# Stage order of the variance and finishing steps in the GLA and differential-attention parts of the shared plan

A Trainium2 kernel in raw Bass, reviewed for correctness before it was run.

## The reference

~~~python
import math
import jax, jax.numpy as jnp
from jax import lax
import numpy as np
D_MODEL = 1024
BATCH = 1
SEQ = 1024
DEPTH = 1
CHUNK = 64
Q_BLOCK = 128
D_MIX = D_MODEL
GLA_WIDTH = D_MIX // 2
GLA_HEADS = 4
GLA_DV = GLA_WIDTH // GLA_HEADS
GLA_DK = GLA_DV // 2
GLA_LOWRANK = 16
GLA_TAU = 16.0
DIFF_WIDTH = D_MIX - GLA_WIDTH
DIFF_HEADS = 4
DIFF_DV = DIFF_WIDTH // DIFF_HEADS
DIFF_DQK = DIFF_DV // 2
ROPE_DIM = DIFF_DQK // 4
ROPE_THETA = 500000.0
MEM_LEN = 256
CROSS_HEADS = 4
CROSS_DH = D_MODEL // CROSS_HEADS
EPS = 1e-6
GLA_QK = GLA_HEADS * GLA_DK
DIFF_QK = DIFF_HEADS * 2 * DIFF_DQK
IN_SPLITS = (GLA_QK, GLA_QK, GLA_WIDTH, GLA_WIDTH, GLA_LOWRANK,
             DIFF_QK, DIFF_QK, DIFF_WIDTH, DIFF_WIDTH)
D_IN = 2 * GLA_QK + 2 * GLA_WIDTH + GLA_LOWRANK + 2 * DIFF_QK + 2 * DIFF_WIDTH
kernel_name = "hybrid_gla_diffattn_parallel_heads"
def rmsnorm(x, w):
    xf = x.astype(jnp.float32)
    y = xf * lax.rsqrt(jnp.mean(xf * xf, axis=-1, keepdims=True) + EPS)
    return (y * w.astype(jnp.float32)).astype(x.dtype)
def head_rmsnorm(o, w):
    o = o.astype(jnp.float32)
    return o * lax.rsqrt(jnp.mean(o * o, axis=-1, keepdims=True) + EPS) * w.astype(jnp.float32)
def split_cols(proj):
    outs, start = [], 0
    for width in IN_SPLITS:
        outs.append(proj[..., start:start + width])
        start += width
    return outs
def rope_tables(positions):
    pos = positions.astype(jnp.float32)
    inv_freq = ROPE_THETA ** (-(jnp.arange(0, ROPE_DIM, 2, dtype=jnp.float32) / ROPE_DIM))
    ang = pos[..., None] * inv_freq
    cos = jnp.concatenate([jnp.cos(ang), jnp.cos(ang)], axis=-1)
    sin = jnp.concatenate([jnp.sin(ang), jnp.sin(ang)], axis=-1)
    return cos, sin
def partial_rope(t, cos, sin):
    t = t.astype(jnp.float32)
    rot, rest = t[..., :ROPE_DIM], t[..., ROPE_DIM:]
    half = ROPE_DIM // 2
    r1, r2 = rot[..., :half], rot[..., half:]
    c = cos[:, :, None, None, :]
    s = sin[:, :, None, None, :]
    rotated = rot * c + jnp.concatenate([-r2, r1], axis=-1) * s
    return jnp.concatenate([rotated, rest], axis=-1)
def gla_chunked(q, k, v, g):
    B, S = q.shape[0], q.shape[1]
    N = S // CHUNK
    def to_chunks(t):
        return t.astype(jnp.float32).reshape(B, N, CHUNK, GLA_HEADS, -1).transpose(0, 3, 1, 2, 4)
    q, k, v, g = to_chunks(q), to_chunks(k), to_chunks(v), to_chunks(g)
    q = q * (GLA_DK ** -0.5)
    G = jnp.cumsum(g, axis=3)
    q_dec = q * jnp.exp(G)
    k_inv = k * jnp.exp(-G)
    causal = jnp.tril(jnp.ones((CHUNK, CHUNK), dtype=bool))
    scores = jnp.einsum('bhncd,bhnsd->bhncs', q_dec, k_inv)
    scores = jnp.where(causal, scores, 0.0)
    o_intra = jnp.einsum('bhncs,bhnse->bhnce', scores, v)
    G_last = G[:, :, :, -1:, :]
    kv_chunk = jnp.einsum('bhncd,bhnce->bhnde', k * jnp.exp(G_last - G), v)
    decay = jnp.exp(G_last[:, :, :, 0, :])
    def step(state, inp):
        dec, kv = inp
        return dec[..., None] * state + kv, state
    init = jnp.zeros((B, GLA_HEADS, GLA_DK, GLA_DV), jnp.float32)
    _, states = lax.scan(step, init, (decay.transpose(2, 0, 1, 3), kv_chunk.transpose(2, 0, 1, 3, 4)))
    states = states.transpose(1, 2, 0, 3, 4)
    o_inter = jnp.einsum('bhncd,bhnde->bhnce', q_dec, states)
    o = o_intra + o_inter
    return o.transpose(0, 2, 3, 1, 4).reshape(B, S, GLA_HEADS, GLA_DV)
def diff_attention(q, k, v, lam):
    B, S = q.shape[0], q.shape[1]
    NB = S // Q_BLOCK
    qh = q.astype(jnp.float32).transpose(0, 2, 3, 1, 4)
    kh = k.astype(jnp.float32).transpose(0, 2, 3, 1, 4)
    vh = v.astype(jnp.float32).transpose(0, 2, 1, 3)
    key_chunk = jnp.arange(S) // CHUNK
    q_blocks = qh.reshape(B, DIFF_HEADS, 2, NB, Q_BLOCK, DIFF_DQK).transpose(3, 0, 1, 2, 4, 5)
    scale = DIFF_DQK ** -0.5
    def one_block(args):
        qb, bi = args
        qpos = bi * Q_BLOCK + jnp.arange(Q_BLOCK)
        allowed = key_chunk[None, :] <= (qpos // CHUNK)[:, None]
        s = jnp.einsum('bhmqd,bhmkd->bhmqk', qb, kh) * scale
        s = jnp.where(allowed, s, -jnp.inf)
        p = jax.nn.softmax(s, axis=-1)
        a = p[:, :, 0] - lam * p[:, :, 1]
        return jnp.einsum('bhqk,bhke->bhqe', a, vh)
    o = lax.map(one_block, (q_blocks, jnp.arange(NB)))
    return o.transpose(1, 0, 3, 2, 4).reshape(B, S, DIFF_HEADS, DIFF_DV)
def cross_attention(h, mem_n, w_q, w_kv, w_o):
    B, S, _ = h.shape
    M = mem_n.shape[1]
    q = (h @ w_q).reshape(B, S, CROSS_HEADS, CROSS_DH)
    kv = mem_n @ w_kv
    k = kv[..., :D_MODEL].reshape(B, M, CROSS_HEADS, CROSS_DH)
    v = kv[..., D_MODEL:].reshape(B, M, CROSS_HEADS, CROSS_DH)
    s = jnp.einsum('bqhd,bkhd->bhqk', q, k).astype(jnp.float32) * (CROSS_DH ** -0.5)
    p = jax.nn.softmax(s, axis=-1).astype(v.dtype)
    o = jnp.einsum('bhqk,bkhd->bqhd', p, v).reshape(B, S, D_MODEL)
    return o @ w_o
def setup_inputs(seed: int = 0) -> dict:
    key = jax.random.key(seed)
    ks = jax.random.split(key, 24)
    f32 = jnp.float32
    nrm = lambda k, shape, scale: jax.random.normal(k, shape, f32) * scale
    x = jax.random.normal(ks[0], (BATCH, SEQ, D_MODEL), f32)
    mem = jax.random.normal(ks[1], (BATCH, MEM_LEN, D_MODEL), f32)
    start = jax.random.randint(ks[2], (BATCH, 1), 0, 1024, dtype=jnp.int32)
    positions = (start + jnp.arange(SEQ, dtype=jnp.int32)[None, :]).astype(jnp.int32)
    return {
        "x": x,
        "mem": mem,
        "positions": positions,
        "norm_mix_w": 1.0 + nrm(ks[3], (DEPTH, D_MODEL), 0.02),
        "w_in": nrm(ks[4], (DEPTH, D_MODEL, D_IN), D_MODEL ** -0.5),
        "w_alpha2": nrm(ks[5], (DEPTH, GLA_LOWRANK, GLA_QK), GLA_LOWRANK ** -0.5),
        "b_alpha2": nrm(ks[6], (DEPTH, GLA_QK), 0.1),
        "gla_norm_w": 1.0 + nrm(ks[7], (DEPTH, GLA_DV), 0.02),
        "lam_q1": nrm(ks[8], (DEPTH, DIFF_DQK), 0.1),
        "lam_k1": nrm(ks[9], (DEPTH, DIFF_DQK), 0.1),
        "lam_q2": nrm(ks[10], (DEPTH, DIFF_DQK), 0.1),
        "lam_k2": nrm(ks[11], (DEPTH, DIFF_DQK), 0.1),
        "diff_norm_w": 1.0 + nrm(ks[12], (DEPTH, DIFF_DV), 0.02),
        "w_out": nrm(ks[13], (DEPTH, D_MIX, D_MODEL), D_MIX ** -0.5),
        "norm_cross_w": 1.0 + nrm(ks[14], (DEPTH, D_MODEL), 0.02),
        "norm_mem_w": 1.0 + nrm(ks[15], (DEPTH, D_MODEL), 0.02),
        "w_cq": nrm(ks[16], (DEPTH, D_MODEL, D_MODEL), D_MODEL ** -0.5),
        "w_ckv": nrm(ks[17], (DEPTH, D_MODEL, 2 * D_MODEL), D_MODEL ** -0.5),
        "w_co": nrm(ks[18], (DEPTH, D_MODEL, D_MODEL), D_MODEL ** -0.5),
        "final_norm_w": 1.0 + nrm(ks[19], (D_MODEL,), 0.02),
    }
def reference(x, mem, positions, norm_mix_w, w_in, w_alpha2, b_alpha2, gla_norm_w,
              lam_q1, lam_k1, lam_q2, lam_k2, diff_norm_w, w_out,
              norm_cross_w, norm_mem_w, w_cq, w_ckv, w_co, final_norm_w):
    B, S, _ = x.shape
    f32 = jnp.float32
    cos, sin = rope_tables(positions)
    for l in range(DEPTH):
        h = rmsnorm(x, norm_mix_w[l])
        proj = h @ w_in[l]
        gq, gk, gv, ggate, ga, dq, dk, dv, dgate = split_cols(proj)
        g_logit = (ga @ w_alpha2[l] + b_alpha2[l]).astype(f32)
        g = jax.nn.log_sigmoid(g_logit) / GLA_TAU
        o_gla = gla_chunked(gq.reshape(B, S, GLA_HEADS, GLA_DK),
                            gk.reshape(B, S, GLA_HEADS, GLA_DK),
                            gv.reshape(B, S, GLA_HEADS, GLA_DV),
                            g.reshape(B, S, GLA_HEADS, GLA_DK))
        o_gla = head_rmsnorm(o_gla, gla_norm_w[l]) * jax.nn.silu(
            ggate.astype(f32).reshape(B, S, GLA_HEADS, GLA_DV))
        lam_init = 0.8 - 0.6 * math.exp(-0.3 * l)
        lam = (jnp.exp(jnp.sum(lam_q1[l].astype(f32) * lam_k1[l].astype(f32)))
               - jnp.exp(jnp.sum(lam_q2[l].astype(f32) * lam_k2[l].astype(f32))) + lam_init)
        q = partial_rope(dq.reshape(B, S, DIFF_HEADS, 2, DIFF_DQK), cos, sin)
        k = partial_rope(dk.reshape(B, S, DIFF_HEADS, 2, DIFF_DQK), cos, sin)
        o_diff = diff_attention(q, k, dv.reshape(B, S, DIFF_HEADS, DIFF_DV), lam)
        o_diff = head_rmsnorm(o_diff, diff_norm_w[l]) * (1.0 - lam_init) * jax.nn.silu(
            dgate.astype(f32).reshape(B, S, DIFF_HEADS, DIFF_DV))
        mixed = jnp.concatenate([o_gla.reshape(B, S, GLA_WIDTH),
                                 o_diff.reshape(B, S, DIFF_WIDTH)], axis=-1).astype(x.dtype)
        x = x + mixed @ w_out[l]
        hc = rmsnorm(x, norm_cross_w[l])
        mem_n = rmsnorm(mem, norm_mem_w[l])
        x = x + cross_attention(hc, mem_n, w_cq[l], w_ckv[l], w_co[l])
    return rmsnorm(x, final_norm_w)
_drawn_inputs = setup_inputs
def setup_inputs(seed=0):
    import zlib
    import numpy as np
    out = dict(_drawn_inputs(seed))
    spreads = {}
    factors = {'norm_mix_w': 3.011,
     'b_alpha2': 3.294,
     'gla_norm_w': 7.163,
     'lam_k1': 8.0,
     'lam_q2': 8.0,
     'diff_norm_w': 8.0,
     'norm_cross_w': 8.0,
     'norm_mem_w': 8.0,
     'final_norm_w': 2.838}
    for name, (base, spread) in spreads.items():
        noise = np.random.default_rng([zlib.crc32(name.encode()), seed]).standard_normal(out[name].shape)
        drawn = base * np.exp(spread * noise) if base else spread * noise
        out[name] = __import__('jax').numpy.asarray(drawn.astype(out[name].dtype))
    for name, factor in factors.items():
        out[name] = (out[name] * factor).astype(out[name].dtype)
    return out
~~~

## The kernel before

This version passed the check below.

Parts that the change does not touch are left out, as marked.

~~~python
import math
from contextlib import ExitStack
import numpy as np
from concourse import mybir
F32 = mybir.dt.float32
F32R = mybir.dt.float32r
BF16 = mybir.dt.bfloat16
I32 = mybir.dt.int32
U32 = mybir.dt.uint32
ALU = mybir.AluOpType
ACT = mybir.ActivationFunctionType
AX = mybir.AxisListType
P = 128
S, D, M = 1024, 1024, 256
TT, KT, MT = S // P, D // P, M // P
EPS = 1e-6
CH = 64
GH, GDK, GDV, RANK = 4, 64, 128, 16
DH_N, DQK, DV = 4, 64, 128
XH, XD = 4, 256
ROPE, THETA = 16, 500000.0
LAM_INIT = 0.8 - 0.6 * math.exp(0.0)
NPAIR = GH // 2
NCH = S // CH
GLA_STEPS, DIFF_STEPS = NPAIR * TT, DH_N * TT
NEG = -1e30
C_GQ, C_GK, C_GV, C_GG, C_GA, C_DQ = 0, 256, 512, 1024, 1536, 1552
WC = 512
NW = 13
NRAW = 4
NSTAGE = 4
NV = 11
GROUPS = [("gqk",)] + [("gla", p) for p in range(NPAIR)] + [("diff", h) for h in range(DH_N)]
GROUPS += [("ck", 0), ("ck", 1), ("cv", 0), ("cv", 1), ("out", 0), ("out", 1)]
for _half in range(2):
    GROUPS += [("cq", 0), ("cq", 1), ("co", 0), ("co", 1)]
def group_stages():
    use = [[("G0", n, c) for n in range(2) for c in range(4)]]
    use += [[("proj", p * TT + t) for t in range(TT)] for p in range(NPAIR)]
    use += [[("proj", GLA_STEPS + h * TT + t) for t in range(TT)] for h in range(DH_N)]
    use += [[("K", 4 * g + c) for c in range(4)] for g in range(2)]
    use += [[("V", g, m) for m in range(MT)] for g in range(2)]
    use += [[("X", g, t) for t in range(TT)] for g in range(2)]
    for half in range(2):
        use += [[("Q", half, 2 * g + c // 2, c % 2) for c in range(4)] for g in range(2)]
        use += [[("C", half, g, t) for t in range(TT // 2)] for g in range(2)]
    return use
def stages():
    plan = [("zeros",)]
    def load(tiles):
        for n in range(len(tiles) + 2):
            if n < len(tiles):
                plan.append(("sq", tiles[n]))
            if 1 <= n <= len(tiles):
                plan.append(("scale", tiles[n - 1]))
            if n >= 2:
                plan.extend(("tr", tiles[n - 2], kk) for kk in range(2))
                if tiles[n - 2] == 2:
                    plan.append(("const",))
    load([0, 1, 2, 3])
    plan.extend([("ga", 0), ("sq", 4), ("G0", 0, 0), ("z", 0), ("scale", 4), ("sq", 5), ("tr", 4, 0), ("tr", 4, 1)])
    plan.extend([("scale", 5), ("sq", 6), ("scale", 6), ("sq", 7), ("scale", 7), ("gate", 0)])
    plan.extend([("G0", 0, 1), ("G0", 0, 2), ("G0", 0, 3)])
    plan.extend(("tr", t, kk) for t in (5, 6, 7) for kk in range(2))
    plan.extend([("G0e", 0, c) for c in range(4)])
    plan.extend([("ga", 1), ("sq", TT), ("sq", TT + 1), ("G0", 1, 0), ("scale", TT), ("scale", TT + 1), ("rope",), ("z", 1)])
    plan.extend([("gate", 1), ("G0", 1, 1), ("G0", 1, 2)])
    plan.extend(("tr", t, kk) for t in (TT, TT + 1) for kk in range(2))
    plan.extend([("G0", 1, 3)] + [("G0e", 1, c) for c in range(4)])
    plan.append(("glaprep",))
    plan.extend([("proj", 0), ("qk", 0), ("kdT", 0)])
    for s in range(GLA_STEPS):
        plan.extend([("sc", s), ("kv", s)])
        if s + 1 < GLA_STEPS:
            plan.extend([("qk", s + 1), ("kdT", s + 1)])
        if s:
            plan.extend([("ovar", s - 1), ("ofin", s - 1)])
        plan.extend([("proj", s + 1), ("o", s)])
    plan.extend([("proj", GLA_STEPS + 1), ("ovar", GLA_STEPS - 1), ("ofin", GLA_STEPS - 1), ("TQK", 0)])
    for i in range(DIFF_STEPS):
        plan.append(("S", i))
        if i >= 2:
            plan.extend([("pvvar", i - 2), ("pvfin", i - 2)])
        if i + 1 < DIFF_STEPS:
            plan.append(("TQK", i + 1))
        plan.append(("comb", i))
        if i + 2 < DIFF_STEPS:
            plan.append(("proj", GLA_STEPS + i + 2))
        if i == DIFF_STEPS - 1:
            plan.append(("K", 0))
        if i:
            plan.append(("PV", i - 1))
        plan.extend(("T", i, g) for g in range(i % TT // 4 + 1))
    last = DIFF_STEPS - 1
    plan.extend([("pvvar", last - 1), ("pvfin", last - 1), ("K", 1), ("K", 2), ("PV", last), ("pvvar", last)])
    plan.extend([("pvfin", last), ("Ke", 0)])
    plan.extend([("loadm", 0), ("loadm", 1), ("K", 3), ("Ke", 1), ("Ke", 2), ("Ke", 3)])
    fill = [[("K", c), ("Ke", c)] for c in range(4, 8)] + [[("V", g, m)] for g in range(2) for m in range(MT)]
    for t in range(TT):
        plan.extend(fill[t])
        plan.extend(("MT", t, kk) for kk in range(2))
        if t + 2 < TT:
            plan.append(("loadm", t + 2))
    plan.extend(("loadx", t) for t in range(TT))
    plan.append(("loadw",))
    for t in range(TT):
        plan.append(("X", 0, t))
    for t in range(TT):
        plan.extend([("X", 1, t), ("nsq", t)])
        if 1 <= t <= 4:
            plan.extend(("HT", t - 1, kk) for kk in range(2))
    for half in range(2):
        plan.extend([("Q", half, 0, 0), ("Q", half, 0, 1), ("SC", half, 0), ("Q", half, 1, 0),
                     ("soft", half, 0), ("Q", half, 1, 1)])
        turned = [("HT", t, kk) for t in range(4, TT) for kk in range(2)] if half == 0 else []
        for h in range(1, XH):
            plan.extend([("SC", half, h), ("PT", half, h - 1, 0), ("PT", half, h - 1, 1)])
            if h + 1 < XH:
                plan.extend([("Q", half, h + 1, 0), ("soft", half, h)])
                plan.extend([("O", half, h - 1, 0), ("Q", half, h + 1, 1), ("O", half, h - 1, 1)])
            else:
                plan.extend(turned[:2])
                plan.extend([("soft", half, h), ("O", half, h - 1, 0)])
                plan.extend(turned[2:4])
                plan.append(("O", half, h - 1, 1))
                plan.extend(turned[4:])
        plan.extend([("PT", half, XH - 1, 0), ("PT", half, XH - 1, 1), ("O", half, XH - 1, 0), ("O", half, XH - 1, 1)])
        for t in range(4):
            plan.append(("C", half, 0, t))
        for t in range(4):
            plan.append(("C", half, 1, t))
            plan.append(("fin", 4 * half + t))
    return plan
def with_weights(plan):
    use = group_stages()
    place = {stage: n for n, stage in enumerate(plan)}
    def behind(stage):
        n = place[stage]
        if stage[0] == "proj":
            ends = ("o",) if stage[1] <= GLA_STEPS else ("T",)
            while n + 1 < len(plan) and not (plan[n][0] in ends and plan[n + 1][0] not in ends):
                n += 1
        elif stage[0] == "Q" and stage[2] % 2 == stage[3] == 1:
            while plan[n][0] != "PT":
                n += 1
            n += 1
        return plan[n]
    after = {}
    for g in range(1, len(use)):
        before = use[g - 1]
        early = NW - KT
        for k in range(KT):
            where = before[(k + 1) * len(before) // (early + 1)] if k < early and len(before) > 4 else (
                before[min(k // 2, len(before) - 2)] if k < early else before[-1])
            after.setdefault(behind(where), []).append(("w", g * KT + k))
    for k in range(KT):
        after.setdefault(("tr", k // 2, 1), []).append(("w", k))
    out = []
    for stage in plan:
        out.append(stage)
        out.extend(sorted(after.get(stage, [])))
    order = [stage[1] for stage in out if stage[0] == "w"]
    assert order == sorted(order)
    return out
PLAN = with_weights(stages())
SEEN = {}
NTH = {}
for _stage in PLAN:
    SEEN[_stage[0]] = SEEN.get(_stage[0], 0) + 1
    NTH[_stage] = SEEN[_stage[0]]
def at(kind, *which):
    return NTH[(kind, *which)]
def rings(kinds):
    out = {}
    for stage in PLAN:
        if stage[0] in kinds:
            out[stage] = len(out)
    return out
TR = rings({"TQK", "T", "MT", "HT", "PT"})
PJ = rings({"K", "V", "X", "Q", "O", "C"})
PJ_BANKS = (0, 2, 3, 1)
GROUP_OF = {stage: g for g, use in enumerate(group_stages()) for stage in use}
FIRST_USE = {use[0] for use in group_stages()}
LAST_USE = {use[-1] for use in group_stages()}
SPLIT = rings({"Ke", "V", "Q", "O"})
def new_states(s):
    n = 2 * (s % TT) + 1
    return [n, n + 1] if n + 1 < NCH else [n]
def state_no(s, n):
    return s // TT * (NCH - 1) + n
def wait(eng, sem, value):
    if value > 0:
        eng.wait_ge(sem, value)
def build(nc, a, out):
    with ExitStack() as ctx:
        def sb(name, shape, dt=F32, stack=ctx):
            return stack.enter_context(nc.sbuf_tensor(name, shape, dt))
        def sem(name):
            return ctx.enter_context(nc.semaphore(name))
        bank0 = ctx.enter_context(nc.psum_tensor("bank0", [P, 512], F32))
        bank1 = ctx.enter_context(nc.psum_tensor("bank1", [P, 512], F32))
        wide = ctx.enter_context(nc.psum_tensor("banks2to5", [P, 4, 512], F32))
        last2 = ctx.enter_context(nc.psum_tensor("banks6to7", [P, 2, 512], F32))
        banks = [bank0[:, :], bank1[:, :]] + [wide[:, j, :] for j in range(4)] + [last2[:, j, :] for j in range(2)]
        actT_hi = sb("actT_hi", [P, KT, S], F32R)
        actT_lo = sb("actT_lo", [P, KT, S], F32R)
        w_hi = sb("w_hi", [P, NW, WC], F32R)
        w_lo = sb("w_lo", [P, NW, WC], F32R)
        w_raw = sb("w_raw", [P, NRAW, WC])
        ident = sb("ident", [P, P])
        gla_mask = sb("gla_mask", [P, P])
        row_pick = sb("row_pick", [P, P], BF16)
        row_neg = sb("row_neg", [P, CH], BF16)
        nw_mix = sb("nw_mix", [P, KT])
        nw_cross = sb("nw_cross", [P, KT])
        nw_mem = sb("nw_mem", [P, KT])
        nw_head = sb("nw_head", [P, 2])
        scale_out = sb("scale_out", [P, 2])
        rope_c = sb("rope_c", [P, TT, ROPE])
        rope_s = sb("rope_s", [P, TT, ROPE])
        neg_lam = sb("neg_lam", [P, 1])
        neg_half = sb("neg_half", [P, 4])
        junk = sb("junk", [P, D], BF16)
        sq_in = sb("sq_in", [P, TT + MT])
        var_in = sb("var_in", [P, TT + MT])
        rs_in = sb("rs_in", [P, TT + MT])
        sq_x = sb("sq_x", [P, 2 * TT])
        var_x = sb("var_x", [P, 2 * TT])
        rs_x = sb("rs_x", [P, 2 * TT])
        sq_o = sb("sq_o", [P, 2, 2])
        var_o = sb("var_o", [P, 2, 2])
        rs_o = sb("rs_o", [P, 2, 2])
        decay = sb("decay", [P, NPAIR, NCH])
        b_gate = sb("b_gate", [P, NPAIR])
        rot_c = sb("rot_c", [P, 4, ROPE])
        rot_s = sb("rot_s", [P, 4, ROPE])
        neg_max = sb("neg_max", [P, 2, 2])
        neg_maxs = sb("neg_maxs", [P, 2, 2])
        exp_sum = sb("exp_sum", [P, 2, 2])
        inv_sum = sb("inv_sum", [P, 1])
        map_ratio = sb("map_ratio", [P, 1])
        eps_sum = sb("eps_sum", [P, 2])
        x_negmax = sb("x_negmax", [P, 4])
        x_negmaxs = sb("x_negmaxs", [P, 4])
        x_sum = sb("x_sum", [P, 4])
        x_inv = sb("x_inv", [P, 4])
        part1 = ExitStack()
        memT_hi = sb("memT_hi", [P, KT, M], F32R, part1)
        memT_lo = sb("memT_lo", [P, KT, M], F32R, part1)
        gate = sb("gate", [P, 512], F32, part1)
        mix_out = sb("mix_out", [P, 512], F32, part1)
        tanh_g = sb("tanh_g", [P, 256], F32, part1)
        o_f = sb("o_f", [P, 2, 2, P], F32, part1)
        pv_f = sb("pv_f", [P, 2, P], F32, part1)
        zone_z = ExitStack()
        q_dec = sb("q_dec", [P, NPAIR, S], F32, zone_z)
        k_inv = sb("k_inv", [P, NPAIR, S], F32, zone_z)
        k_end = sb("k_end", [P, NPAIR, S], F32, zone_z)
        zone_z.close()
        qkT_hi = sb("qkT_hi", [P, 2, S], F32R, part1)
        qkT_lo = sb("qkT_lo", [P, 2, S], F32R, part1)
        prob = sb("prob", [P, 2, S], F32, part1)
        zone_a = ExitStack()
        stage_in = sb("stage_in", [P, NSTAGE, D], F32, zone_a)
        g_u = sb("g_u", [P, NPAIR, 512], F32, zone_a)
        g_l = sb("g_l", [P, NPAIR, 512], F32, zone_a)
        g_keep = sb("g_keep", [P, 512], F32, zone_a)
        ga_raw = sb("ga_raw", [P, KT, RANK], F32, zone_a)
        ga_both = sb("ga_both", [P, KT, P], F32R, zone_a)
        gaT = sb("gaT", [2 * RANK, 512], F32, zone_a)
        wa2 = sb("wa2", [2 * RANK, GH * GDK], F32, zone_a)
        lam_in = sb("lam_in", [P, 4, DQK], F32, zone_a)
        lam_pr = sb("lam_pr", [P, 2, DQK], F32, zone_a)
        lam_s = sb("lam_s", [P, 4], F32, zone_a)
        pos_i = sb("pos_i", [P, TT], I32, zone_a)
        pos_f = sb("pos_f", [P, TT], F32, zone_a)
        ang = sb("ang", [P, TT, ROPE // 2], F32, zone_a)
        ang_k = sb("ang_k", [P, TT, ROPE // 2], I32, zone_a)
        ang_f = sb("ang_f", [P, TT, ROPE // 2], F32, zone_a)
        ang2 = sb("ang2", [P, 2, TT, ROPE // 2], F32, zone_a)
        ang_w = sb("ang_w", [P, 2, TT, ROPE // 2], F32, zone_a)
        sin2 = sb("sin2", [P, 2, TT, ROPE // 2], F32, zone_a)
        zone_a.close()
        dv2 = sb("dv2", [P, NV, 2, P], F32R, part1)
        qk_tok = sb("qk_tok", [P, 2, 4, DQK], F32, part1)
        zone_b = ExitStack()
        q_hi = sb("q_hi", [P, 2, 4, CH], F32R, zone_b)
        q_lo = sb("q_lo", [P, 2, 4, CH], F32R, zone_b)
        k_hi = sb("k_hi", [P, 2, P], F32R, zone_b)
        k_lo = sb("k_lo", [P, 2, P], F32R, zone_b)
        ke_hi = sb("ke_hi", [P, 2, P], F32R, zone_b)
        ke_lo = sb("ke_lo", [P, 2, P], F32R, zone_b)
        v2 = sb("v2", [P, 2, 2, 256], F32R, zone_b)
        sc_f = sb("sc_f", [P, 2, P], F32, zone_b)
        sc_hi = sb("sc_hi", [P, 2, P], F32R, zone_b)
# ... lines 296 to 313 left out
        mixed = nc.dram_tensor("mixed", (S, D), F32, kind="Internal").ap()
# ... lines 315 to 381 left out
        def ring_job(stage):
            kind, *w = stage
            ps = banks[6 + TR[stage] % 2]
            if kind == "TQK":
                c = cols(w[0] % TT)
                return qkT_hi[:, :, c], qkT_lo[:, :, c], ps[:, 0:256].rearrange("p (j c) -> p j c", j=2)
# ... lines 388 to 412 left out
        def _(sp):
# ... lines 414 to 446 left out
            for stage in PLAN:
# ... lines 448 to 451 left out
                elif kind == "w":
                    if w[0] + NRAW < len(GROUPS) * KT:
                        sp.wait_ge(w_dve, w[0] + 1)
                        load_weight(w[0] + NRAW)
                elif kind == "ofin":
                    s = w[0]
                    p, t = divmod(s, TT)
                    sp.wait_ge(of_dve, at("ofin", s))
                    sp.dma_start(mixed[cols(t), 256 * p:256 * p + 256],
                                 mix_out[:, 256 * (s % 2):256 * (s % 2) + 256]).then_inc(d_mixg[s % 2], 16)
                elif kind == "pvfin":
                    i = w[0]
                    h, t = divmod(i, TT)
                    sp.wait_ge(pf_dve, at("pvfin", i))
                    sp.dma_start(mixed[cols(t), GH * GDV + P * h:GH * GDV + P * h + P],
                                 mix_out[:, P * (i % 4):P * (i % 4) + P]).then_inc(d_mixd[i % 4], 16)
                elif kind == "loadm":
                    t = w[0]
                    if t == 0:
                        for j in range(2):
                            sp.wait_ge(d_mixg[j], 16 * GLA_STEPS // 2)
                        for j in range(4):
                            sp.wait_ge(d_mixd[j], 16 * DIFF_STEPS // 4)
# ... lines 475 to 490 left out
        def _(pool):
# ... lines 492 to 504 left out
            for stage in PLAN:
# ... lines 506 to 509 left out
                elif kind == "o":
                    j = w[0] % 2
                    rsqrt(rs_o[:, j, :], var_o[:, j, :], 2, o_dve, at("o", w[0]), o_pool)
                elif kind == "PV":
                    j = w[0] % 2
                    rsqrt(rs_o[:, j, 0:1], var_o[:, j, 0:1], 1, pv_dve, at("PV", w[0]), pv_pool)
                elif kind == "nsq":
                    c = slice(w[0], w[0] + 1)
# ... lines 518 to 522 left out
        def _(act):
# ... lines 524 to 529 left out
            def square(src, total, sem_done, value):
# ... lines 531 to 533 left out
                act.activation(junk[:, 0:n], src, ACT.Square, accum_out=total).then_inc(sem_done, 1)
                squared.append((sem_done, value))
            def copy(dst, src, scale=1.0):
                return act.activation(dst, src, ACT.Copy, scale=scale)
            for stage in PLAN:
# ... lines 539 to 599 left out
                elif kind == "kdT":
# ... lines 601 to 604 left out
                    copy(ke_hi[:, s % 2, :], bank1[:, 0:P]).then_inc(kd_act, 1)
                elif kind == "proj" and w[0] < GLA_STEPS:
                    s = w[0]
                    act.wait_ge(pj_pe, s + 1)
# ... lines 609 to 627 left out
                elif kind == "o":
                    s = w[0]
                    act.wait_ge(o_sum, s + 1)
                    for hh in range(2):
                        square(o_f[:, s % 2, hh, :], sq_o[:, s % 2, hh:hh + 1], o_act, 2 * s + hh + 1)
                elif kind == "proj":
                    s = w[0]
                    i = s - GLA_STEPS
                    act.wait_ge(pj_pe, s + 1)
                    if i >= 2:
                        act.wait_ge(ring_pe, TR[("TQK", i - 2)] + 1)
                    copy(qk_tok[:, i % 2, :, ROPE:DQK],
                         bank0[:, 0:256].rearrange("p (j c) -> p j c", j=4)[:, :, ROPE:DQK])
# ... lines 641 to 643 left out
                    act.activation(tanh_g[:, 0:P], bank0[:, 384:512], ACT.Tanh, scale=0.5).then_inc(pj_act, 1)
                elif kind in ("TQK", "T", "MT", "HT", "PT"):
                    act.wait_ge(ring_pe, TR[stage] + 1)
                    if stage == ("TQK", 0):
                        act.wait_ge(qk_dve, GLA_STEPS)
                        act.wait_ge(kd_pe, GLA_STEPS)
                    elif kind == "TQK":
                        act.wait_ge(s_pe, w[0])
                    elif stage == ("T", 0, 0):
                        act.wait_ge(of_dve, GLA_STEPS)
                    elif kind == "T":
                        act.wait_ge(pv_pe, w[0])
                    elif kind == "MT":
                        act.wait_ge(pj_pe, GLA_STEPS + DIFF_STEPS)
                    elif kind == "HT":
                        act.wait_ge(pr_pe, PJ[("X", 1, w[0])] + 1 if w[0] < 4 else PJ[("Q", 0, 3, 1)] + 1)
# ... lines 660 to 664 left out
                elif kind == "S":
# ... lines 666 to 675 left out
                    last.then_inc(s_act, 1)
                elif kind == "PV":
                    i = w[0]
                    act.wait_ge(pv_sum, i + 1)
# ... lines 680 to 718 left out
        def _(dve):
# ... lines 720 to 728 left out
            for stage in PLAN:
# ... lines 730 to 800 left out
                elif kind == "gate":
# ... lines 802 to 810 left out
                    G = g_l[:, :, :].rearrange("p a (j c) -> p (a j) c", c=CH)
# ... lines 812 to 848 left out
                elif kind == "kdT":
                    s = w[0]
                    dve.wait_ge(kd_act, s + 1)
                    lo_part(ke_lo[:, s % 2, :], bank1[:, 0:P], ke_hi[:, s % 2, :]).then_inc(kd_dve, 1)
                elif kind == "proj" and w[0] < GLA_STEPS:
                    s = w[0]
                    dve.wait_ge(pj_act, s + 1)
# ... lines 856 to 885 left out
                elif kind == "o":
# ... lines 887 to 889 left out
                    dve.tensor_reduce(o_f[:, s % 2, :, :], halves, AX.X, ALU.add).then_inc(o_sum, 1)
                elif kind == "ovar":
                    s = w[0]
                    dve.wait_ge(o_act, 2 * s + 2)
                    dve.tensor_scalar(var_o[:, s % 2, :], sq_o[:, s % 2, :], 1.0 / GDV, EPS,
                                      ALU.mult, ALU.add).then_inc(o_dve, 1)
                elif kind == "ofin":
                    s = w[0]
                    j = s % 2
# ... lines 899 to 905 left out
                    last.then_inc(of_dve, 1)
                elif kind == "proj":
                    s = w[0]
                    i = s - GLA_STEPS
                    t = i % TT
                    if i == 0:
                        dve.wait_ge(dve_c, 4)
                    dve.wait_ge(pj_act, s + 1)
                    lo_part(dv2[:, i % NV, 1, :], bank0[:, 256:384], dv2[:, i % NV, 0, :])
                    dve.wait_ge(of_dve, GLA_STEPS - (i < 2))
                    wait(dve, pf_dve, i - 3)
                    dve.scalar_tensor_tensor(gate[:, P * (i % 4):P * (i % 4) + P], tanh_g[:, 0:P], 1.0,
# ... lines 918 to 922 left out
                    if i >= 2:
                        dve.wait_ge(ring_pe, TR[("TQK", i - 2)] + 1)
                    dve.tensor_tensor(rot_s[:, :, 0:h], ps[:, :, h:ROPE], sn[:, :, 0:h], ALU.mult)
                    dve.tensor_tensor(rot_s[:, :, h:ROPE], ps[:, :, 0:h], sn[:, :, h:ROPE], ALU.mult)
                    then_wait(dve.tensor_tensor(rot_c[:, :, :], ps[:, :, 0:ROPE], cs, ALU.mult))
                    dve.tensor_tensor(rot, rot_c[:, :, :], rot_s[:, :, :], ALU.add).then_inc(pj_dve, 1)
                elif kind in ("TQK", "T", "MT", "HT", "PT"):
                    hi, lo, ps = ring_job(stage)
                    dve.wait_ge(ring_act, TR[stage] + 1)
# ... lines 932 to 940 left out
                elif kind == "comb":
# ... lines 942 to 950 left out
                    dve.scalar_tensor_tensor(prob[:, 0, 0:n], prob[:, 1, 0:n], map_ratio[:, :],
                                             prob[:, 0, 0:n], ALU.mult, ALU.add).then_inc(s_dve, 1)
                elif kind == "PV":
                    i = w[0]
                    dve.wait_ge(pv_pe, i + 1)
                    halves = bank1[:, 0:2 * P].rearrange("p (a c) -> p c a", a=2)
                    dve.tensor_reduce(pv_f[:, i % 2, :], halves, AX.X, ALU.add).then_inc(pv_sum, 1)
                elif kind == "pvvar":
                    i = w[0]
                    j = i % 2
                    dve.wait_ge(pv_act, i + 1)
                    dve.scalar_tensor_tensor(var_o[:, j, 0:1], sq_o[:, j, 0:1], 1.0 / DV, eps_sum[:, j:j + 1],
                                             ALU.mult, ALU.add).then_inc(pv_dve, 1)
                elif kind == "pvfin":
                    i = w[0]
                    dve.wait_ge(pv_pool, i + 1)
                    if i < 4:
                        dve.wait_ge(d_mixg[i // 2], 16 * GLA_STEPS // 2)
                    else:
                        dve.wait_ge(d_mixd[i % 4], 16 * (i // 4))
# ... lines 971 to 1014 left out
        def _(pe):
# ... lines 1016 to 1053 left out
            for stage in PLAN:
# ... lines 1055 to 1088 left out
                elif kind == "kdT":
# ... lines 1090 to 1094 left out
                    pe.transpose(bank1[:, 0:P], k_end[:, p, cols(t)], ident[:, :]).then_inc(kd_pe, 1)
                elif kind == "proj":
                    s = w[0]
                    wait(pe, pj_dve, s)
# ... lines 1099 to 1132 left out
                elif kind == "o":
# ... lines 1134 to 1160 left out
                    last.then_inc(o_pe, 1)
                elif kind == "TQK":
                    i = w[0]
                    pe.wait_ge(pj_dve, GLA_STEPS + i + 1)
                    if i == 0:
                        pe.wait_ge(o_sum, GLA_STEPS)
                    tok = qk_tok[:, i % 2, :, :].rearrange("p (j m) c -> p j (m c)", j=2)
                    turn(stage, [tok[:, 0, :], tok[:, 1, :]])
                elif kind == "S":
                    i = w[0]
                    t = i % TT
                    n = P * (t + 1)
                    pe.wait_ge(ring_dve, TR[("TQK", i)] + 1)
                    wait(pe, s_act, i)
                    if i == 0:
                        pe.wait_ge(dve_c, 1)
                        pe.wait_ge(st_dve, state_no(GLA_STEPS - 1, NCH - 1))
                    for g in range(0, n, 512):
                        keys = slice(g, min(g + 512, n))
# ... lines 1180 to 1193 left out
                elif kind == "T":
                    i, g = w
                    pe.wait_ge(s_dve, i + 1)
                    turn(stage, [prob[:, 0, cols(b)] for b in range(4 * g, min(4 * g + 4, i % TT + 1))])
                elif kind == "PV":
                    i = w[0]
                    t = i % TT
                    pe.wait_ge(ring_dve, TR[("T", i, t // 4)] + 1)
                    wait(pe, pv_sum, i)
                    if i == 0:
                        pe.wait_ge(kd_dve, GLA_STEPS)
                    for b in range(t + 1):
                        v = (i - t + b) % NV
# ... lines 1207 to 1210 left out
                elif kind == "K":
                    ps = late_bank(stage)
                    if w[0] == 0:
                        pe.wait_ge(pj_dve, GLA_STEPS + DIFF_STEPS)
                    if w[0] == 1:
                        pe.wait_ge(s_act, DIFF_STEPS)
# ... lines 1217 to 1278 left out
NAMES = ["x", "mem", "positions", "norm_mix_w", "w_in", "w_alpha2", "b_alpha2", "gla_norm_w", "lam_q1", "lam_k1",
         "lam_q2", "lam_k2", "diff_norm_w", "w_out", "norm_cross_w", "norm_mem_w", "w_cq", "w_ckv", "w_co",
         "final_norm_w"]
def kernel(**inputs):
# ... lines 1283 to 1286 left out
    for name in NAMES:
        array = np.ascontiguousarray(inputs[name])
        arrays[f"in_{name}"] = array
        args[name] = nc.dram_tensor(f"in_{name}", array.shape, mybir.dt.from_np(array.dtype),
                                    kind="ExternalInput").ap()
    out = nc.dram_tensor("out", (1, S, D), F32, kind="ExternalOutput").ap()
# ... lines 1293 to 1296 left out
~~~

## The change

The change issues the small per-head variance step earlier, so that the rsqrt on the Pool engine runs behind the next step's score work instead of being waited for at once. In the GLA loop `ovar` moves ahead of `sc`/`kv`. In the differential loop `pvvar` moves ahead of `S`. At the tail the first `K` projection goes between `pvvar` and `pvfin`, so the Vector engine has other work while Pool answers.

~~~diff
--- before.py
+++ after.py
@@ -69,19 +69,23 @@
     plan.extend([("G0", 1, 3)] + [("G0e", 1, c) for c in range(4)])
     plan.append(("glaprep",))
     plan.extend([("proj", 0), ("qk", 0), ("kdT", 0)])
     for s in range(GLA_STEPS):
+        if s:
+            plan.append(("ovar", s - 1))
         plan.extend([("sc", s), ("kv", s)])
         if s + 1 < GLA_STEPS:
             plan.extend([("qk", s + 1), ("kdT", s + 1)])
         if s:
-            plan.extend([("ovar", s - 1), ("ofin", s - 1)])
+            plan.append(("ofin", s - 1))
         plan.extend([("proj", s + 1), ("o", s)])
-    plan.extend([("proj", GLA_STEPS + 1), ("ovar", GLA_STEPS - 1), ("ofin", GLA_STEPS - 1), ("TQK", 0)])
+    plan.extend([("ovar", GLA_STEPS - 1), ("proj", GLA_STEPS + 1), ("ofin", GLA_STEPS - 1), ("TQK", 0)])
     for i in range(DIFF_STEPS):
+        if i >= 2:
+            plan.append(("pvvar", i - 2))
         plan.append(("S", i))
         if i >= 2:
-            plan.extend([("pvvar", i - 2), ("pvfin", i - 2)])
+            plan.append(("pvfin", i - 2))
         if i + 1 < DIFF_STEPS:
             plan.append(("TQK", i + 1))
         plan.append(("comb", i))
         if i + 2 < DIFF_STEPS:
@@ -91,9 +95,9 @@
         if i:
             plan.append(("PV", i - 1))
         plan.extend(("T", i, g) for g in range(i % TT // 4 + 1))
     last = DIFF_STEPS - 1
-    plan.extend([("pvvar", last - 1), ("pvfin", last - 1), ("K", 1), ("K", 2), ("PV", last), ("pvvar", last)])
+    plan.extend([("pvvar", last - 1), ("K", 1), ("pvfin", last - 1), ("K", 2), ("PV", last), ("pvvar", last)])
     plan.extend([("pvfin", last), ("Ke", 0)])
     plan.extend([("loadm", 0), ("loadm", 1), ("K", 3), ("Ke", 1), ("Ke", 2), ("Ke", 3)])
     fill = [[("K", c), ("Ke", c)] for c in range(4, 8)] + [[("V", g, m)] for g in range(2) for m in range(MT)]
     for t in range(TT):
~~~

## The check

The check is the build for the chip, then a run in the instruction-level simulator with its race detector on. The run must end, and the outputs must be finite and agree with the reference within bounds. The ways it can end:

A. it passes
B. a data race: two accesses to the same memory (SBUF, PSUM or DRAM) that nothing orders, a PSUM bank conflict among them
C. a semaphore race: a wait that different increments can meet, or an increment or clear that is not ordered with a wait and can change what the wait sees
D. deadlock or hang: instructions wait on each other for ever, whether the build finds the cycle, the simulator stops, or the run times out
E. NaN or inf turns up in an output or on the way
F. wrong values: finite, but they differ from the reference by more than the check allows
G. a read of memory that was never written or still holds another tile's data, or an access out of bounds
H. the build refuses the kernel: no space, an operand or instruction that the hardware rules do not allow, or a check of the builder such as low-precision accumulation
I. the chip stops the program with an error

## The review, before the run

Every engine walks the same `PLAN`, so the question is which programs change. In the code shown, `ovar` and `pvvar` have branches only on the Vector engine, and `ofin`/`pvfin` only on Vector and SP. PE, ACT and Pool therefore keep their instruction order. SP changes in one place, where `("pvfin", 30)` now follows the weight stages attached to `("K", 1)`.

**Weight placement.** `with_weights` reads neighbours in the plan, so it could shift.
- For `proj` up to 16, `behind` stops where `plan[n]` is `o` and the next stage is not. The next stage is now `ovar`, so it still stops at the same `o`. `proj(16)` still lands on `o(15)`.
- For later `proj`, it stops at the end of a `T` run. The next stage is now `pvvar` or `S`, neither of which is `T`.
- The `K` anchors return themselves. Weights 64,65 / 66,67 / 68 / 69–71 follow K0 / K1 / K2 / K3, so the `sorted` assertion holds.

**Counts.** `NTH`, `TR`, `PJ` and `SPLIT` number stages within their kinds, and no kind is permuted. `at("o", s)`, `at("PV", i)` and `at("pvfin", i)` keep their values.

**Deadlock, GLA.** `ovar(s)` waits `o_act >= 2*s + 2`. ACT posts those in `o(s)`, after `o_sum >= s + 1`, which Vector posts in its own `o(s)`. Both precede the new position. Pool's `o(s)` looks ahead to `o_dve`, whose producer only moved earlier. At the seam, `proj(17)` waits `of_dve >= 15`; `ofin(14)` is in trip 15, so this is met without `ofin(15)`.

**Deadlock, differential.** `pvvar(i-2)` waits `pv_act >= i-1`. ACT's `PV(i-2)` is in trip i-1, before `T(i-1, …)`, whose `ring_act` Vector has already awaited.

**Deadlock, tail.**
- Weights 66 and 67 reuse the slots of 53 and 54, last read by the final differential projection. Their loads are issued at SP's stages 62 and 63, both earlier.
- SP's `w_dve >= 67` and `68` are met by Vector stages that also precede `pvfin(30)`.
- `pvfin(30)` waits `d_mixd[2] >= 112`, seven transfers, the last from `pvfin(26)`.

**`var_o`.** Two slots, written by Vector and read by Pool. `ovar(s+2)` must follow Pool's read for s. `pvfin` shows `wait_ge(pv_pool, i + 1)`; the matching `ofin` wait lies in left-out, unchanged lines. The new order is ovar(s), ofin(s), ovar(s+1), ofin(s+1), ovar(s+2), so the finish still intervenes. The same holds for pvvar(i), pvfin(i), pvvar(i+2).

**`rs_o`.** Pool's write for s+2 is released by `ovar(s+2)`, which follows `ofin(s)`, the last reader of that slot. At the seam `ofin(14)` and `ofin(15)` precede `pvvar(0)` in trip 2. At the tail `pvfin(29)` in trip 31 precedes `pvvar(31)`.

**`sq_o`.** ACT's square for s+2 waits on the Vector reduction in `o(s+2)`, after `ovar(s)`. `PV(i+2)` is in trip i+3 and `pvvar(i)` in trip i+2.

**`eps_sum`.** This deserves the least trust, since its writer is not shown. It needs the exponent sums, so `comb(i)` is the natural writer into slot i%2. `pvvar(i-2)` still sits before `comb(i)`, and `pvvar(30)` reads slot 0 after `comb(31)` wrote slot 1. The Trainium skill's VectorE page says same-engine read-after-write needs a semaphore; a whole trip of waits separates `comb(i)` from `pvvar(i)`.

**`o_f`, `pv_f`, `gate`, `mix_out`.** The next writer of each slot still comes after the finishing stage. `pvfin(30)` reads `pv_f` slot 0, while `PV(31)` writes slot 1. `proj(17)` writes gate columns 128–255, while `ofin(15)` uses 256–511.

**PSUM.** The moved instructions touch no PSUM. K1 is still released on PE by `s_act >= 32`, independently of `pvfin`.

**Output collection.** `loadm` still waits for 16·8 on each `d_mixg` and each `d_mixd`.

No arithmetic, shape, dtype or allocation changes.

Chances: A 94%, B 2%, C 0.5%, D 2%, E 0.3%, F 0.7%, G 0.3%, H 0.1%, I 0.1%.

Forecast: A

## The result

The version passed the check. It also gave the right result on a Trainium2 chip.

## An earlier try

An earlier version of this change deadlocked:

~~~text
DeadlockException: Deadlock detected!
simulate(): machine quiescent with 19 timeline(s) still parked — deadlock:
  core 0 I-2106: parked on SemWait { wait: SyncWait { sync_type: semaphore, id: 189, ant_name: Some("pv_done"), wait_mode: sem_ge_imm, wait_value: Some(32), wait_reg: None }, receive_overhead_ns: 8 }
  core 0 I-2108: parked on DeviceAcquire { device: Engine { engine: Activation, component: WAIT_STAGE }, role: OTHER, parts: DeviceParts { mask: 65535, mode: 0 } }
  core 0 I-319: parked on SemWait { wait: SyncWait { sync_type: semaphore, id: 189, ant_name: Some("pv_done"), wait_mode: sem_ge_imm, wait_value: Some(32), wait_reg: None }, receive_overhead_ns: 0 }
  core 0 I-4630: parked on SemWait { wait: SyncWait { sync_type: semaphore, id: 191, ant_name: Some("late_proj_hi"), wait_mode: sem_ge_imm, wait_value: Some(1), wait_reg: None }, receive_overhead_ns: 7 }
  core 0 I-4632: parked on DeviceAcquire { device: Engine { engine: DVE, component: WAIT_STAGE }, role: OTHER, parts: DeviceParts { mask: 65535, mode: 0 } }
[cut]
~~~

From that version to this one:

~~~diff
--- before.py
+++ after.py
@@ -91,19 +91,19 @@
         if i + 2 < DIFF_STEPS:
             plan.append(("proj", GLA_STEPS + i + 2))
         if i == DIFF_STEPS - 1:
             plan.append(("K", 0))
         if i:
             plan.append(("PV", i - 1))
         plan.extend(("T", i, g) for g in range(i % TT // 4 + 1))
     last = DIFF_STEPS - 1
     plan.extend([("pvvar", last - 1), ("K", 1), ("pvfin", last - 1), ("K", 2), ("PV", last), ("pvvar", last)])
-    plan.extend([("Ke", 0), ("pvfin", last)])
+    plan.extend([("pvfin", last), ("Ke", 0)])
     plan.extend([("loadm", 0), ("loadm", 1), ("K", 3), ("Ke", 1), ("Ke", 2), ("Ke", 3)])
     fill = [[("K", c), ("Ke", c)] for c in range(4, 8)] + [[("V", g, m)] for g in range(2) for m in range(MT)]
     for t in range(TT):
         plan.extend(fill[t])
         plan.extend(("MT", t, kk) for kk in range(2))
         if t + 2 < TT:
             plan.append(("loadm", t + 2))
     plan.extend(("loadx", t) for t in range(TT))
     plan.append(("loadw",))
~~~

## Which parts matter

Each of these was run through the same check:

- the change without its part at lines 73 to 73 (from `plan.extend([("sc", s), ("kv", s)])`) of the kernel before: deadlocked ("DeadlockException: Deadlock detected! / simulate(): machine quiescent with 26 timeline(s) still parked — deadlock: /   core 0 I-121: parked on SemWait { wait: SyncWait { sync_type: semaphore, id: 176, ant_name: Some("gla_out_done"), wait_mode: sem_ge_imm, wait_value: Some(1), wait_reg: None }, receive_overhead_ns: 0 }")
- the change without its part at lines 77 to 83 (from `plan.extend([("ovar", s - 1), ("ofin", s - 1)])`) of the kernel before: failed with a data race ("RaceCondition: Single-core race (core 0) / WRITE(var_o) without proper synchronization with prior op READ(var_o) which is Pool instruction #22, but this WRITE is only synchronized with Pool instructions through #21. / Prior Instruction I-591 :  PL TensorTensor wait:S[gla_out_var]>=1 out=[dt.float32@rs_o_set:[[4, 128], [1, 2]]] in=[dt.float32@var_o_set:[[4, 128], [1, 2]], dt.float32@neg_half_set:[[4, 128], [1, 2]]] op=AluOpType.pow  update:S[gla_out_rsqrt]++1")
- the change without its part at lines 95 to 95 (from `plan.extend([("pvvar", last - 1), ("pvfin", last - 1), ("K", 1), ("K",`) of the kernel before: passed the check

## Why

All engines walk one `PLAN`. The moved stages reorder mainly the Vector engine's program, and SP's at one tail place, so the change stands or falls on what each wait now has in front of it.

**`var_o`, two slots.** Vector writes it in `ovar(s)` through `var_o[:, s % 2, :]`. Pool reads it through `rsqrt(rs_o[:, j, :], var_o[:, j, :], 2, o_dve, at("o", w[0]), o_pool)`. The printed `ovar` waits only for ACT, `dve.wait_ge(o_act, 2 * s + 2)`, never for Pool. What protects the slot is that `ofin(s)` stands between `ovar(s)` and `ovar(s+2)`. Its Pool wait is not printed; `pvfin` shows the twin, `dve.wait_ge(pv_pool, i + 1)`.

The run without the part at lines 77 to 83 tests this. There `ovar(0)` stands before `sc(1)` and again before `ofin(0)`. The report names Pool's read behind `wait:S[gla_out_var]>=1`, which is `at("o", 0)`. The second `ovar(0)` writes the slot with no `ofin(0)` between, so nothing orders it behind that read.

**`ovar` before `ofin`.** Without the part at line 73, `ovar(0)` to `ovar(14)` are gone and only `ovar(15)`, after the loop, remains.
- `ofin(0)` comes first in Vector's order, and `ovar(15)` far behind it.
- Pool's `o(0)` waits for one `o_dve` increment, which now only `ovar(15)` could give.
- Vector then stops at `ofin(0)`, on Pool by analogy with `pvfin`. The report shows a wait parked on `gla_out_done >= 1`, very likely SP's wait for `ofin(0)`.

So the two edits are one move. A hoist ahead of `o(s)` would also hang, because ACT's squares wait for the `o_sum` that Vector posts in `o(s)` (not run).

**The tail.** The passing plan keeps `pvfin(31)` before `Ke(0)`, and the earlier try had the two swapped.
- In that try `Ke(0)` came first on Vector and `pvfin(31)` after it.
- Vector waited for `late_proj_hi >= 1`, the first entry of `SPLIT`, so it stood at `Ke(0)`.
- ACT waited for `pv_done >= 32`. SP's line `sp.wait_ge(pf_dve, at("pvfin", i))` gives 32 at i = 31, so `pv_done` is very likely `pf_dve`.
- Vector posts that increment in `pvfin(31)`, behind its own wait, so each engine waited for the other.

Restoring the order removed the cycle. ACT's lines for `Ke` are left out, so the stage at which ACT stood, and that ACT is the one to post `late_proj_hi`, are inferences.

**K1 between `pvvar(30)` and `pvfin(30)`.** Without this part the check still passes, so neither order is needed for correctness.

**Gate wait at the seam.** `proj(17)` is i = 1 and waits `of_dve >= 16 - 1 = 15`. `ofin(14)` lies in trip 15, so `ofin(15)` may follow `proj(17)`.

**Not settled.** No run tests the `pvvar` hoist by itself, since it shares a part with the GLA edits. The writer of `eps_sum` and `ofin`'s Pool wait are left out. No timing is shown, so a gain is unproven.

## On a chip

The version also gave the right result on a Trainium2 chip, so little stays open beyond rare timings and speed. The Trainium skill, "VectorE: DVE Perf Modes", says the pipeline drain does not make a same-engine read-after-write safe without a semaphore or an intervening operation. `pvvar` reads `eps_sum`, whose writer is not shown, so the printed code does not settle that point; the passed check and the right result on a chip are the evidence for it.

## The review in hindsight

The forecast was right. The deciding step was the `var_o` paragraph: it saw that the slot is safe because "the finish still intervenes" between two writes. The run with `ovar(0)` issued twice produced that very race. The PSUM paragraph, which called the release of K1 independent of `pvfin`, fits the run in which that part was left out and the check passed.

Two remarks remain. The tail section works out `pvfin(30)` and the weight slots but never asks why `pvfin(31)` must precede `Ke(0)`. The earlier try shows that to be a hard order. The change did not move that pair, and ACT's `Ke` lines are left out, so the forecast did not hang on it. The place given the least trust was `eps_sum`, while the runs that failed point at `var_o` and at the order of finishing stages.

## What to carry to other kernels

When stages move in a plan that every engine follows, look for buffers whose writer has no wait on the reader. Their safety may lie in another stage that waits for the reader and stands between two writes; if so, that stage must stay between them. For each moved stage that waits on another engine, check that this engine does not first need an increment posted later in the mover's own program; the swap of `Ke(0)` and `pvfin(31)` hung that way. A stage moved by two edits must occur exactly once: zero times hung here and twice raced.
